# A change to a kernel

A Trainium2 kernel in Tile. Each change is traced through the code before it is run; then its result is given, and at the end why.

## The inputs

From the reference program:

~~~python
D_MODEL = 1024
BATCH = 1
SEQ = 1024
DEPTH = 1
DEC_BATCH = 8
DEC_SEQ = 8
PAST_LEN = 2048
PAGE_SIZE = 128
HEAD_DIM = 64
ATT_WIDTH = D_MODEL // 2
ATT_HEADS = ATT_WIDTH // HEAD_DIM
ATT_KV_HEADS = ATT_HEADS // 4
ATT_GROUP = ATT_HEADS // ATT_KV_HEADS
KV_WIDTH = ATT_KV_HEADS * HEAD_DIM
WINDOW = 128
MLSTM_WIDTH = D_MODEL - ATT_WIDTH
MLSTM_DV = 128
MLSTM_HEADS = MLSTM_WIDTH // MLSTM_DV
MLSTM_DK = MLSTM_DV // 2
MQK_WIDTH = MLSTM_HEADS * MLSTM_DK
MLSTM_CHUNK = 64
MIX_WIDTH = ATT_WIDTH + MLSTM_WIDTH
IN_WIDTH = ATT_WIDTH + 2 * KV_WIDTH + 2 * MQK_WIDTH + 2 * MLSTM_WIDTH + 2 * MLSTM_HEADS
MEM_TOKENS = 256
CROSS_HEADS = 4
CROSS_HEAD_DIM = 64
CROSS_WIDTH = CROSS_HEADS * CROSS_HEAD_DIM
FFN_HIDDEN = -(-(8 * D_MODEL) // (3 * 256)) * 256
FORGET_BIAS = 3.0
EPS = 1e-6
kernel_name = "hymba_swa_sink_mlstm_decoder_step"
~~~

The reference program's inputs, by name, type and shape:

~~~text
x_prompt: float32 [1, 1024, 1024]
x_sample: float32 [8, 8, 1024]
mem_prompt: float32 [1, 256, 1024]
cache_swa_k: float32 [1, 8, 128, 2, 64]
cache_swa_v: float32 [1, 8, 128, 2, 64]
state_mlstm_C: float32 [1, 8, 4, 128, 64]
state_mlstm_n: float32 [1, 8, 4, 64]
state_mlstm_m: float32 [1, 8, 4]
cache_mem_k: float32 [1, 8, 256, 4, 64]
cache_mem_v: float32 [1, 8, 256, 4, 64]
w_in: float32 [1, 1024, 2312]
b_igate: float32 [1, 4]
b_fgate: float32 [1, 4]
attn_sinks: float32 [1, 8]
g_mlstm_head: float32 [1, 512]
w_out: float32 [1, 1024, 1024]
g_mix: float32 [1, 1024]
g_cross: float32 [1, 1024]
g_mem: float32 [1, 1024]
w_cq: float32 [1, 1024, 256]
w_ck: float32 [1, 1024, 256]
w_cv: float32 [1, 1024, 256]
w_co: float32 [1, 256, 1024]
g_ffn: float32 [1, 1024]
w_gate: float32 [1, 1024, 2816]
w_up: float32 [1, 1024, 2816]
w_down: float32 [1, 2816, 1024]
g_final: float32 [1024]
~~~

## The kernel

This version passes the check below. Parts that the changes do not touch are left out, as marked.

~~~python
from contextlib import ExitStack, nullcontext
import numpy as np
import concourse.bass as bass
import concourse.tile as tile
from concourse import mybir
from concourse._compat import with_exitstack
F32 = mybir.dt.float32
F32R = mybir.dt.float32r
AF = mybir.ActivationFunctionType
ALU = mybir.AluOpType
AX = mybir.AxisListType
P = 128
D = 1024
NK = D // P
TP = 1024
TS = 64
T = TP + TS
NB = TP // P
# ... lines 19 to 24 stand in the diff
EPS = 1e-6
NEG = -1.0e30
V_MIX, V_CROSS, V_FFN, V_FIN, V_MEM = 0, 8, 16, 24, 32
V_HEAD, V_BG, V_SINK, V_SROW, V_M0T, V_M0R = 40, 44, 52, 60, 61, 65
V_N = 73
C_ID, C_CAUS, C_CAUSS, C_BM, C_M0, C_M1 = 0, 128, 256, 320, 328, 584
C_N = 840
C_TRI, C_LAST, C_TRIS, C_LASTS = 0, 128, 256, 320
C_GN = 384
@with_exitstack
def tile_hymba_step(
    ctx: ExitStack,
    tc: tile.TileContext,
    xT, memT, win_f, win_a, win_b, wout, wcq, wck, wcv, wco, wgu, wdn,
    vec, cst, cst_g, cst_sw, cst_sel, swa_kT, swa_v, st_C, cm_k, cm_v,
    o_y, o_kp, o_vp, o_Cp, o_mp, o_mk, o_mv, o_ks, o_vs, o_Cs, o_ms,
):
    nc = tc.nc
    V, A, G, TE = nc.vector, nc.scalar, nc.gpsimd, nc.tensor
    kp = ctx.enter_context(tc.tile_pool(name="kp", bufs=1))
    dr = ctx.enter_context(tc.tile_pool(name="dr", bufs=1, space=bass.MemoryType.DRAM))
    mix = ExitStack()
    sl = mix.enter_context(tc.tile_pool(name="sl", bufs=1))
    wp = mix.enter_context(tc.tile_pool(name="wp", bufs=2))
    tp = mix.enter_context(tc.tile_pool(name="tp", bufs=10))
    cp = mix.enter_context(tc.tile_pool(name="cp", bufs=1))
# ... lines 51 to 53 left out
    def slot(tag, shape, dt=F32, name="slot"):
        return (kp if tag in "mzr" else sl).tile([P] + shape, dt, tag=tag, name=name, bufs=BUFS[tag])
# ... lines 56 to 79 left out
    def split(hi, lo, src, scale=None, eng=None):
        if scale is None:
            A.activation(hi, src, AF.Copy)
            (eng or V).tensor_tensor(lo, src, hi.bitcast(F32), ALU.subtract)
        else:
            if eng is V:
                V.tensor_scalar_mul(hi, src, scale)
            else:
                A.activation(hi, src, AF.Copy, scale=scale)
            V.scalar_tensor_tensor(lo, src, scale, hi.bitcast(F32), ALU.mult, ALU.subtract)
    def load_w(src, nk, nf=P, tag=None, eng=None):
        raw = wp.tile([P, nk, nf], F32, tag="wraw", name="wraw", bufs=2)
        for i, a in enumerate(src if isinstance(src, list) else [src]):
            nc.sync.dma_start(raw[:, i * a.shape[1]:(i + 1) * a.shape[1], :], a)
# ... lines 94 to 96 left out
        else:
            hi, lo = slot(tag, [nk, nf], F32R, name="whis"), slot(tag, [nk, nf], F32R, name="wlos")
        split(hi, lo, raw, eng=eng)
        return hi, lo
    def load_ahead(srcs):
        todo, ahead = iter(srcs), []
        def step():
            for src, eng in todo:
                ahead.append(load_w(src, 8, eng=eng))
                break
# ... lines 107 to 113 left out
        mm(out, ahi, blo, False, False, skip)
        return mm(out, alo, bhi, False, stop, skip)
    def gemm_chunk(w, xs, c0, c1, k0=0):
        hi, lo = w
        acc = mmps()
        n = len(xs)
        for k in range(n):
            mm3(acc[:, :c1 - c0], hi[:, k0 + k, :], lo[:, k0 + k, :],
                xs[k][0][:, c0:c1], xs[k][1][:, c0:c1], k == 0, k == n - 1)
        return acc[:, :c1 - c0]
# ... lines 124 to 129 stand in the diff
        xr.append(slot("cm"[k % 2], [T], name="xraw"))
        nc.sync.dma_start(xr[k], xT[k])
        xt = "x" if k < 6 else "z"
        hi, lo = slot(xt, [T], F32R, name="xhi"), slot(xt, [T], F32R, name="xlo")
        split(hi, lo, xr[k], gcol(V_MIX, k), V if k % 2 else A)
        xs.append((hi, lo))
        if k == 0:
            w = load_w(win_f[0], NK)
        if k == 0:
            w1 = load_w(win_f[1], NK)
    nc.sync.dma_start(c, cst)
    sums = []
    for k in range(NK):
        sq = slot("q", [T], name="sq")
        A.activation(sq, xr[k], AF.Square)
        if k % 4 == 0:
            sums.append(sq)
        else:
            (G if k < 4 else V).tensor_tensor(sums[-1], sums[-1], sq, ALU.add)
    rstd = slot("r", [T], name="rstd")
    acc3, acc4 = [scps(), scps(), ops([512])], [mmps() for _ in range(3)]
    for k in range(NK):
        for w_, ac in ((w, acc3), (w1, acc4)):
            for (c0, c1), a in zip(CH, ac):
                last = mm3(a[:, :c1 - c0], w_[0][:, k, :], w_[1][:, k, :],
                           xs[k][0][:, c0:c1], xs[k][1][:, c0:c1], k == 0, k == NK - 1)
    for c0, c1 in CH:
        s_ps = ptps([512])
        with tc.issue_after(last.ins):
            for i in range(2):
                mm(s_ps[:, :c1 - c0], ones, sums[i][:, c0:c1], i == 0, i == 1)
        rstd_from(rstd[:, c0:c1], s_ps[:, :c1 - c0], D)
    kf = slot("q", [T], name="kf")
    kn = cp.tile([P, TS], F32, name="kn")
    khi, klo = slot("c", [T], F32R, name="khi"), slot("c", [T], F32R, name="klo")
    for (c0, c1), a in zip(CH, acc3):
        V.tensor_tensor(kf[:, c0:c1], a[:, :c1 - c0], rstd[:, c0:c1], ALU.mult)
        split(khi[:, c0:c1], klo[:, c0:c1], kf[:, c0:c1])
    M4 = [None] * 4
    M4[2] = slot("m", [T], name="mqk")
    for (c0, c1), a in zip(CH, acc4):
        V.scalar_tensor_tensor(M4[2][:, c0:c1], a[:, :c1 - c0], 0.125, rstd[:, c0:c1], ALU.mult, ALU.mult)
    nc.sync.dma_start(o_kp, kf[:, TP - P:TP])
    V.tensor_copy(kn, kf[:, TP:T])
    rt = small(NB + 1, "rt", 1)
    V.memset(rt, 0.0)
    r_ps = ops([16])
    for b in range(NB + 1):
        m = min(P, T - b * P)
        TE.transpose(r_ps[:m, b:b + 1], rstd[0:1, b * P:b * P + m], ident[0:1, 0:1])
    V.tensor_copy(rt[:, :NB], r_ps[:, :NB])
    V.tensor_copy(rt[:TS, NB:NB + 1], r_ps[:TS, NB:NB + 1])
    vp = slot("c", [NB, P], name="vp")
    vs = cp.tile([TS, P], F32, name="vs")
    gt = small((NB + 1) * 8, "gt", 1)
    G.memset(gt, 0.0)
    gt3 = gt.rearrange("p (b e) -> p b e", e=8)
    mvx = [slot("c", [2, 4, 129], name="mvx") for _ in range(4)]
    mvx.append(cp.tile([P, 1, 4, 129], F32, name="mvs"))
    for i in range(5):
        G.memset(mvx[i][:, :, :, P:P + 1], 1.0)
    def tok_w(src, n, per, tags):
        parts = []
        for k0 in range(0, NK, per):
            tag = tags[k0 // per]
            raw = wp.tile([P, per, n], F32, tag="wraw", name="wrawt", bufs=2)
            nc.sync.dma_start(raw, src[:, k0:k0 + per, :])
            hi, lo = slot(tag[0], [per, n], F32R, name="wthi"), slot(tag[-1], [per, n], F32R, name="wtlo")
            split(hi, lo, raw)
            parts.append((hi, lo))
        return lambda k: (parts[k // per][0][:, k % per, :], parts[k // per][1][:, k % per, :])
    def tok_gemm(w, b, n, src=None):
        src = src or xs
        m = min(P, T - b * P)
        acc = mmps()
        for k in range(NK):
            wh, wl = w(k)
            mm3(acc[:m, :n], src[k][0][:, b * P:b * P + m], src[k][1][:, b * P:b * P + m],
# ... lines 208 to 210 left out
    for b in range(NB + 1):
        acc, m = tok_gemm(wa, b, 264)
        r = rt[:m, b:b + 1]
        if b < NB:
            A.activation(vp[:, b, :], acc[:, 0:P], AF.Copy, scale=r)
        else:
            A.activation(vs, acc[:m, 0:P], AF.Copy, scale=r)
        V.scalar_tensor_tensor(gt3[:m, b, :], acc[:m, P:P + 8], r, vv[:m, V_BG:V_BG + 8],
                               ALU.mult, ALU.add)
        A.activation(mvx[b // 2][:m, b % 2, 0, 0:P], acc[:m, 136:264], AF.Copy, scale=r)
    nc.sync.dma_start(o_vp, vp[:, NB - 1, :])
    wb = tok_w(win_b, 384, 2, ("q", "m", "q", "mc"))
    for b in range(NB + 1):
        acc, m = tok_gemm(wb, b, 384)
# ... lines 225 to 230 stand in the diff
        for i in range(2):
            raw = slot("r", [4, 256], name="memraw")
            nc.sync.dma_start(raw, memT[:, 4 * i:4 * i + 4, :])
            hi, lo = slot("q", [4, 256], F32R, name="memhi"), slot("q", [4, 256], F32R, name="memlo")
            for k in range(4):
                split(hi[:, k, :], lo[:, k, :], raw[:, k, :], gcol(V_MEM, 4 * i + k))
                ms.append((hi[:, k, :], lo[:, k, :]))
            sq = slot("c", [4, 256], name="memsq")
            A.activation(sq, raw, AF.Square)
            for k in range(4):
                if i + k == 0:
                    V.tensor_copy(mss, sq[:, 0, :])
                else:
                    V.tensor_tensor(mss, mss, sq[:, k, :], ALU.add)
        for f in range(2):
# ... lines 246 to 259 left out
            V.tensor_tensor(kvf[:, f, :], acc[:, 0:256], mr, ALU.mult)
            nc.sync.dma_start(o_mk[f], kvf[:, f, :])
        w2 = [load_w(wcv[:, 4 * i:4 * i + 4, :], 4, 256) for i in range(2)]
        for b in range(2):
# ... lines 264 to 268 left out
            A.activation(kvf[:, 2 + b, :], acc[:, 0:256], AF.Copy, scale=mrt[:, b:b + 1])
            nc.sync.dma_start(o_mv[b], kvf[:, 2 + b, :])
    NH = (NB + 1) * 4
# ... lines 272 to 282 left out
    V.scalar_tensor_tensor(ab3, fg, -1.0, fg, ALU.mult, ALU.max)
    e, _ = gtmp(1)
    A.activation(e, ab, AF.Exp, scale=-1.0)
    u, _ = gtmp(2)
    V.tensor_scalar_add(u, e, 1.0)
    d1, _ = gtmp(3)
    V.tensor_scalar_add(d1, u, -1.0)
    V.tensor_tensor(d1, e, d1, ALU.subtract)
    ru, _ = gtmp(4)
    V.reciprocal(ru, u)
    V.tensor_tensor(d1, d1, ru, ALU.mult)
    lnu, _ = gtmp(5)
    A.activation(lnu, u, AF.Ln)
    V.tensor_tensor(d1, d1, lnu, ALU.add)
    lf, lf3 = gtmp(6)
    V.tensor_scalar(lf3, fg, 0.0, None, ALU.min)
    V.tensor_tensor(lf, lf, d1, ALU.subtract)
    NP_ = NB * 4
# ... lines 301 to 303 left out
    bb, _ = gsm("g_b")
# ... lines 305 to 308 left out
    V.tensor_tensor(gg3, gt3[:, :, 0:4], bb.rearrange("p (b h) -> p b h", h=4), ALU.subtract)
# ... lines 310 to 317 left out
    V.reduce_max(gmx, grow, axis=AX.X)
# ... lines 319 to 325 left out
    for h in range(4):
        V.tensor_tensor_scan(mend[:, h::4], glast[:, h::4], blast[:, h::4], 0.0, ALU.max, ALU.add)
# ... lines 328 to 335 left out
    m0b, _ = gsm("g_m0")
# ... lines 337 to 345 left out
    Md = dr.tile([NB, 4 * P], F32, name="Md")
    nc.sync.dma_start(Md.rearrange("b (h t) -> (b h) t", h=4), Mr)
    Mds = dr.tile([1, 4 * TS], F32, name="Mds")
    nc.sync.dma_start(Mds.rearrange("o (h t) -> (o h) t", h=4), Ms)
    Wr, Ws = gr[:NP_, 2], gr[:4, 3, 0:TS]
    A.activation(Wr, Mr, AF.Exp, scale=-1.0, bias=m0r)
    V.tensor_tensor(Ws.rearrange("p (b t) -> p b t", t=8),
                    vv[:4, V_M0R:V_M0R + 8].unsqueeze(2).to_broadcast([4, 8, 8]),
                    Ms.rearrange("p (b t) -> p b t", t=8), ALU.subtract)
    A.activation(Ws, Ws, AF.Exp)
    Wd = dr.tile([NB, 4 * P], F32, name="Wd")
    nc.sync.dma_start(Wd.rearrange("b (h t) -> (b h) t", h=4), Wr)
    Wds = dr.tile([1, 4 * TS], F32, name="Wds")
# ... lines 359 to 362 left out
    Mt, _ = gsm("g_M")
# ... lines 364 to 369 left out
    ML, _ = gsm("g_ML")
# ... lines 371 to 373 left out
    wi, _ = gsm("g_wi")
    V.tensor_tensor(wi, m0b, Mt, ALU.subtract)
    A.activation(wi, wi, AF.Exp)
    wk, _ = gsm("g_wk")
    V.tensor_tensor(wk, gg, ML, ALU.subtract)
    A.activation(wk, wk, AF.Exp)
    wc, _ = gsm("g_wc")
    V.tensor_tensor(wc, m0b, ML, ALU.subtract)
# ... lines 382 to 384 left out
    mt, _ = gsm("g_mt")
    V.tensor_tensor(mt, bb, Mt, ALU.add)
    for b in range(8):
        nc.sync.dma_start(o_ms[b:b + 1, :], mt[b * 8 + 7:b * 8 + 8, NP_:NH])
    emt, _ = gsm("g_em")
    A.activation(emt, mt, AF.Exp, scale=-1.0)
    for i, (wi_, pre) in ((1, (2, 0.125)), (2, (3, None)), (3, (4, None))):
        w = load_w(win_f[wi_], NK)
        t = slot("m", [T], name="mqk")
        M4[(i + 2) % 4] = t
        for c0, c1 in CH:
            acc = gemm_chunk(w, xs, c0, c1)
            if pre is not None:
                V.scalar_tensor_tensor(t[:, c0:c1], acc, pre, rstd[:, c0:c1], ALU.mult, ALU.mult)
            else:
                V.tensor_tensor(t[:, c0:c1], acc, rstd[:, c0:c1], ALU.mult)
# ... lines 401 to 408 left out
    def mlstm_w(src, m):
        wb = tmp([2, m], name="wb")
        for h2 in range(2):
            nc.sync.dma_start(wb[h2 * 64:h2 * 64 + 64],
                              src.rearrange("o (j z t) -> o z j t", z=2, t=m)[:, h2].to_broadcast([64, 2, m]))
        return wb
    def mlstm_head_out(nb, blk, m, c0, junk):
# ... lines 416 to 418 left out
        V.scalar_tensor_tensor(rec[:m], rec[:m], -1.0, rec[:m], ALU.mult, ALU.max)
        V.tensor_tensor(rec[:m], rec[:m], emt[:m, blk * 4:blk * 4 + 4], ALU.max)
        V.reciprocal(rec[:m], rec[:m])
        hh = tmp([4, P], name="hh")
        for z in range(2):
            V.tensor_tensor(hh[:m, z::2], nb[z][:m, :, 0:P],
                            rec[:m, z::2].unsqueeze(2).to_broadcast([m, 2, P]), ALU.mult)
# ... lines 426 to 428 left out
        done = rstd_from(q2[:m], q2[:m], P)
        V.tensor_tensor(hh[:m], hh[:m], q2[:m].unsqueeze(2).to_broadcast([m, 4, P]), ALU.mult)
# ... lines 431 to 433 left out
        for h in range(4):
            A.activation(M4[h][:, c0:c0 + m], ht[:, h, :m], AF.Copy, scale=hg[:, h:h + 1])
        return done
    def mlstm_S(blk, m, c0, bc, caus):
        dd = bc
        G.tensor_tensor(dd[:m], caus.unsqueeze(1).to_broadcast([m, 4, m]), bc[:m], ALU.subtract)
        for h in range(4):
            A.activation(dd[:m, h, :], dd[:m, h, :], AF.Exp, bias=gg[:m, blk * 4 + h:blk * 4 + h + 1])
# ... lines 442 to 445 left out
        S = tmp([4, m], name="S")
        for h2 in range(2):
            V.tensor_tensor(S[:m, h2::2], kq[h2][:m, 0:2 * m].rearrange("p (j t) -> p j t", j=2),
                            dd[:m, h2::2], ALU.mult)
        return S
    def mlstm_kw(blk, m, c0):
# ... lines 452 to 455 left out
        V.tensor_tensor(kw[:m], kt[:m].rearrange("p j (h d) -> p (j h) d", h=2),
                        wk[:m, blk * 4:blk * 4 + 4].unsqueeze(2).to_broadcast([m, 4, 64]), ALU.mult)
        return kw
    def mlstm_sample():
# ... lines 460 to 462 left out
        for i in range(2):
            t = slot("c", [2, 4, 129], name="CS")
            nc.sync.dma_start(t, st_C[:, 2 * i:2 * i + 2])
            CS += [t[:, 0], t[:, 1]]
        S = mlstm_S(NB, TS, TP, bc, c[:TS, C_CAUSS:C_CAUSS + TS])
        wb = mlstm_w(Wds, TS)
        QZ = slot("c", [T], name="QZ")
        G.memset(QZ, 0.0)
        for h in range(4):
            pr = slice((h % 2) * 64, (h % 2) * 64 + 64)
            src = M4[h // 2][pr, TP:T].rearrange("p (a b t) -> p a b t", a=4, b=2)
            for b2 in range(2):
                dst = QZ[b2 * 64:b2 * 64 + 64, h * 256:h * 256 + 320].rearrange("p (a x) -> p a x", x=80)
                V.tensor_tensor(dst[:, :, b2 * 8:b2 * 8 + 8], src[:, :, b2, :],
                                wb[pr, h // 2].rearrange("p (a b t) -> p a b t", a=4, b=2)[:, :, b2, :], ALU.mult)
        kw = mlstm_kw(NB, TS, TP)
        mv = mvx[4][:TS, 0]
        nb, num = mlstm_ps()
        for h in range(4):
            mm(num[h][:TS], S[:TS, h, :], mv[:, h, :], True, False)
            for p in range(4):
                mm(num[h][:TS], QZ[:, h * 256 + p * 64:h * 256 + p * 64 + 64], CS[p][:, h, :], False, p == 3)
        done = mlstm_head_out(nb, NB, TS, TP, S.rearrange("p h t -> p (h t)")[:, 0:P])
# ... lines 486 to 492 left out
        for h in range(4):
            kz = tmp([8, 64], name="kz")
            V.tensor_tensor(kz[:TS], kw[:TS, h:h + 1, :].to_broadcast([TS, 8, 64]),
                            c[:TS, C_BM:C_BM + 8].unsqueeze(2).to_broadcast([TS, 8, 64]), ALU.mult)
            for p2 in range(2):
# ... lines 498 to 500 left out
                for p in (2 * p2, 2 * p2 + 1):
                    V.scalar_tensor_tensor(CS[p][:, h, :], CS[p][:, h, :], wcs[:, p * 4 + h:p * 4 + h + 1],
                                           up[:, (p % 2) * 129:(p % 2) * 129 + 129], ALU.mult, ALU.add)
        for p in range(4):
            nc.sync.dma_start(o_Cs[:, p], CS[p])
        return done
    for blk in range(NB):
        if blk == 4:
            mlstm_sample()
        c0 = blk * P
        bc = tmp([4, P], name="bc")
        nc.sync.dma_start(bc.rearrange("p h t -> p (h t)"), Md[blk:blk + 1, :].to_broadcast([P, 4 * P]))
        S = mlstm_S(blk, P, c0, bc, c[:, C_CAUS:C_CAUS + P])
        kw = mlstm_kw(blk, P, c0)
        mv = mvx[blk // 2][:, blk % 2]
        wb = mlstm_w(Wd[blk:blk + 1, :], P)
        for j in range(2):
            G.tensor_tensor(wb[:, j], M4[j][:, c0:c0 + P], wb[:, j], ALU.mult)
        nb, num = mlstm_ps()
        for j in range(2):
            for h in (2 * j, 2 * j + 1):
                mm(num[h], S[:, h, :], mv[:, h, :], True, False)
            for h in (2 * j, 2 * j + 1):
                pr = slice((h % 2) * 64, (h % 2) * 64 + 64)
                mm(num[h], wb[pr, j], CT[pr, j, :], False, True)
        for j in range(2):
            up = ops([129])
            for h2 in range(2):
                mm(up[h2 * 64:h2 * 64 + 64], kw[:, 2 * j + h2, :], mv[:, 2 * j + h2, :])
# ... lines 530 to 535 stand in the diff
        w = load_w(win_f[5 + j], NK)
        t = slot("q", [T], name="qc")
        qc.append(t)
        for c0, c1 in CH:
            acc = gemm_chunk(w, xs, c0, c1)
            V.tensor_tensor(t[:, c0:c1], acc, rstd[:, c0:c1], ALU.mult)
    nsink = small(8, "nsink", 1)
    V.tensor_scalar_mul(nsink, vv[:, V_SINK:V_SINK + 8], -1.0)
    def softmax_pieces(pieces, mx, nbias, es=None):
        n = len(pieces)
        l = small(4, "l", 2)
        for i, a in enumerate(pieces):
            A.activation(a, a, AF.Exp, scale=0.125, bias=nbias[:, i:i + 1], accum_out=l[:, i:i + 1])
        if es is not None:
            V.tensor_tensor(l[:, 0:n], l[:, 0:n], es, ALU.add)
        V.reciprocal(l[:, 0:n], l[:, 0:n])
        for i, a in enumerate(pieces):
            V.tensor_scalar_mul(a, a, l[:, i:i + 1])
    def swa_sample():
        KT = slot("r", [8, P], name="KT")
# ... lines 556 to 558 left out
        VC = slot("c", [8, P], name="VC")
# ... lines 560 to 563 left out
        msk = [tmp([2, 192], name="msk") for _ in range(2)]
# ... lines 565 to 567 left out
        G.memset(QB, 0.0)
# ... lines 569 to 578 left out
        sp = [tmp([2, 192], name="spS") for _ in range(2)]
        mx = small(4, "mx", 2)
        for p in range(4):
            V.tensor_tensor_reduce(sp[p // 2][:, p % 2, :], sc[p // 2][:, (p % 2) * 192:(p % 2) * 192 + 192],
                                   msk[p // 2][:, p % 2, :], 1.0, -3.0e38, ALU.add, ALU.max, mx[:, p:p + 1])
        sr = vv[:, V_SROW:V_SROW + 1]
        nb_ = small(4, "nb", 2)
        V.tensor_scalar(nb_, mx, 0.125, sr, ALU.mult, ALU.max)
        V.tensor_scalar_mul(nb_, nb_, -1.0)
        es = small(4, "es", 2)
        A.activation(es, nb_, AF.Exp, bias=sr)
        softmax_pieces([sp[p // 2][:, p % 2, :] for p in range(4)], mx, nb_, es)
        PT = [tmp([2, 256], name="PTS") for _ in range(2)]
# ... lines 592 to 607 left out
    def swa_unit(blk, jp):
        k0 = max(0, (blk - 1) * P)
        mask = c[:, C_M0:C_M0 + 256] if blk == 0 else c[:, C_M1:C_M1 + 256]
        qhl = tmp([2, 2, P], F32R, name="qhl")
        qh, ql = qhl[:, 0], qhl[:, 1]
        for j2 in range(2):
            split(qh[:, j2, :], ql[:, j2, :], qc[2 * jp + j2][:, blk * P:blk * P + P])
        sc = [scps(), scps()]
        for j2 in range(2):
            cs = slice(j2 * 256, j2 * 256 + 256)
            for z, (a, b_) in enumerate(((qh, khi), (qh, klo), (ql, khi))):
# ... lines 619 to 621 left out
        sp = [tmp([2, 256], name="sp") for _ in range(2)]
        mx = small(4, "mx", 2)
        for kv in range(2):
            for j2 in range(2):
                i = kv * 2 + j2
                V.tensor_tensor_reduce(sp[kv][:, j2, :], sc[kv][:, j2 * 256:j2 * 256 + 256], mask,
                                       1.0, -3.0e38, ALU.add, ALU.max, mx[:, i:i + 1])
        ns = nsink[:, jp * 4:jp * 4 + 4]
        nb_ = small(4, "nb", 2)
        V.scalar_tensor_tensor(nb_, mx, -0.125, ns, ALU.mult, ALU.min)
        es = small(4, "es", 2)
        V.tensor_tensor(es, nb_, ns, ALU.subtract)
# ... lines 634 to 636 left out
        pp = slot("c", [2, 4, P], name="pp")
        for kb in range(2):
# ... lines 639 to 641 left out
            A.activation(pp[:, kb], pt, AF.Copy)
# ... lines 643 to 646 left out
        for j2 in range(2):
            A.activation(qc[2 * jp + j2][:, blk * P:blk * P + P], o[:, j2], AF.Copy)
    def og(h, next_w):
        w = next_w()
        for c0, c1 in CH:
# ... lines 652 to 654 left out
            V.tensor_tensor(t[:, :n], acc, rstd[:, c0:c1], ALU.mult)
            with tc.issue_after(last_norm.ins):
                A.activation(t[:, :n], t[:, :n], AF.Tanh, scale=0.5)
            V.scalar_tensor_tensor(M4[h][:, c0:c1], t[:, :n], 1.0, M4[h][:, c0:c1], ALU.add, ALU.mult)
            yield
    y = []
    def load_y():
        for k in range(NK):
            t = slot("mz"[k // 4], [T], name="y")
            nc.sync.dma_start(t, xT[k])
            y.append(t)
    class Next:
        def __init__(self, gbase, parts=True, tags="x" * NK, local=False):
            self.g, self.xs, self.ss = gbase, [], slot("r", [T], name="ss")
            self.parts, self.tags, self.local = parts, tags, local
            self.rstd = self.last = None
        def add(self, d, c0, c1, sum_eng=G, last=False):
            if self.parts:
                if len(self.xs) <= d:
                    if self.local:
                        t = slot(self.tags[d], [2, 384], F32R, name="nhl")
                        self.xs.append((t[:, 0], t[:, 1]))
                    else:
                        self.xs.append((slot(self.tags[d], [T], F32R, name="nhi"),
                                        slot(self.tags[d], [T], F32R, name="nlo")))
                cs = slice(0, c1 - c0) if self.local else slice(c0, c1)
                split(self.xs[d][0][:, cs], self.xs[d][1][:, cs], y[d][:, c0:c1], gcol(self.g, d))
            if d == 0:
                A.activation(self.ss[:, c0:c1], y[d][:, c0:c1], AF.Square)
            else:
                if self.parts:
                    sq = tp.tile([P, 384], F32, tag="og", name="sq", bufs=2)
                else:
                    sq = tmp([448], name="sq")
                A.activation(sq[:, :c1 - c0], y[d][:, c0:c1], AF.Square)
                if last:
                    self.last = sq
                else:
                    sum_eng.tensor_tensor(self.ss[:, c0:c1], self.ss[:, c0:c1], sq[:, :c1 - c0], ALU.add)
        def finish(self, chunks):
            if self.rstd is None:
                self.rstd = slot("r", [T], name="rstd")
            for c0, c1 in chunks:
                s_ps = ptps([512])
                mm(s_ps[:, :c1 - c0], ones, self.ss[:, c0:c1], True, self.last is None)
                if self.last is not None:
                    mm(s_ps[:, :c1 - c0], ones, self.last[:, :c1 - c0], False, True)
                self.done = rstd_from(self.rstd[:, c0:c1], s_ps[:, :c1 - c0], D)
    def cat_split(srcs):
        cat = []
        for src in srcs:
            hi, lo = slot("x", [T], F32R, name="chi"), slot("x", [T], F32R, name="clo")
            for c0, c1 in CH:
                split(hi[:, c0:c1], lo[:, c0:c1], src[:, c0:c1])
            cat.append((hi, lo))
        return cat
    def wout_mlstm():
        next_w = load_ahead([(win_f[9 + h], V) for h in range(4)]
                            + [([wout[d + i, :, 4:8, :] for i in range(2)], V) for d in range(0, NK, 2)])
        yield
        for h in range(4):
            yield from og(h, next_w)
        tc.keep_in_program_order(nc.scalar.preload_act_table_set("natural_log_exp_and_others"))
        cat = cat_split(M4)
        load_y()
        for d in range(NK):
            if d % 2 == 0:
                w = next_w()
            for c0, c1 in CH:
                acc = gemm_chunk(w, cat, c0, c1, (d % 2) * 4)
                V.tensor_tensor(y[d][:, c0:c1], y[d][:, c0:c1], acc, ALU.add)
                yield
    fill = wout_mlstm()
    next(fill)
    nfill = [1, 1, 1, 2, 1, 1, 2, 1, 1, 2, 3, 3, 3, 3, 3, 3]
    for u in range(2 * NB):
# ... lines 731 to 736 stand in the diff
        pass
    cat = cat_split(qc)
    nx = Next(V_CROSS, tags="xxxxqqqq", local=True)
    kvhl = slot("c", [4, 256], F32R, name="kvhl")
    kvh, kvl = kvhl[:, 0:2], kvhl[:, 2:4]
    split(kvh, kvl, kvf[:, 0:2])
    xq = [slot("c", [T], name="xq") for _ in range(2)]
    oc = [(slot("c", [T], F32R, name="ohi"), slot("c", [T], F32R, name="olo")) for _ in range(2)]
    QC = []
    att = [([wout[2 * d2 + i, :, 0:4, :] for i in range(2)], G) for d2 in range(4)]
    crq = [(wcq[f], V) for f in range(2)]
    next_w = load_ahead(att + att[:1] + crq + att[1:] + att[:1] + crq + att[1:] + crq)
    def wout_att(d2, c0, c1, parts=True):
        w = next_w()
        for d in (2 * d2, 2 * d2 + 1):
            acc = gemm_chunk(w, cat, c0, c1, (d % 2) * 4)
# ... lines 753 to 758 stand in the diff
            G.memset(QC[0], 0.0)
        for f in range(2):
            w = next_w()
            acc = gemm_chunk(w, nx.xs, 0, c1 - c0)
            if f == 0:
                nx.finish([(c0, c1)])
            V.tensor_tensor(xq[f][:, c0:c1], acc, nx.rstd[:, c0:c1], ALU.mult)
            if c1 == T:
                for h2 in range(2):
                    pr = slice(h2 * 64, h2 * 64 + 64)
                    V.tensor_copy(QC[0][pr, f, :, 2 * f + h2, :],
                                  xq[f][pr, TP:T].rearrange("p (b t) -> p b t", t=8))
    def nmax(dst, src):
        V.tensor_reduce(dst, src, AX.X, ALU.max)
    def cross_unit(pair, f):
# ... lines 774 to 777 left out
        for i in range(2):
            ts = slice(i * P, i * P + P)
            for z, (a, b_) in enumerate(((0, kvh), (0, kvl), (1, kvh))):
# ... lines 781 to 783 left out
        sp = [tmp([2, 256], name="sp") for _ in range(2)]
        for h2 in range(2):
# ... lines 786 to 789 left out
            for i in range(2):
                A.activation(sp[h2][:, i, :], sc[h2][:, i * 256:i * 256 + 256], AF.Exp,
                             scale=0.125, bias=nb_[:, i:i + 1], accum_out=l[:, i:i + 1])
# ... lines 793 to 796 left out
        for kb in range(2):
# ... lines 798 to 802 left out
            A.activation(pp, pt, AF.Copy)
# ... lines 804 to 807 left out
    def cross_sample():
        kts = [slot("x", [2, 2, 256], name="ck") for _ in range(2)]
        vts = [slot("x", [2, 2, 256], name="cv") for _ in range(2)]
        for g in range(2):
# ... lines 812 to 824 left out
            A.activation(sp, sc, AF.Exp, scale=0.125, bias=nb_[:, 0:1], accum_out=l[:, 0:1])
# ... lines 826 to 849 left out
    def load_wo():
        for i in range(2):
            wo.append(load_w(wco[i], NK, tag="q"))
    def co(d, c0, c1):
        acc = gemm_chunk(wo[d // 4], oc, c0, c1, 2 * (d % 4))
        V.tensor_tensor(y[d][:, c0:c1], y[d][:, c0:c1], acc, ALU.add)
    for d2 in range(4):
        wout_att(d2, *CH[0])
    wout_att(0, *CH[1], parts=False)
    cq(*CH[0])
    for d in range(2):
        nx.add(d, *CH[1])
    for f in range(2):
        cross_unit(0, f)
    for d2 in range(1, 4):
        wout_att(d2, *CH[1])
    wout_att(0, *CH[2], parts=False)
    cq(*CH[1])
    for d in range(2):
        nx.add(d, *CH[2])
    for f in range(4):
        cross_unit(1 + f // 2, f % 2)
    for d2 in range(1, 4):
        wout_att(d2, *CH[2])
# ... lines 874 to 878 left out
    rf = slot("r", [T], name="rf")
    yd = dr.tile([2, 4, P, 2, SET], F32, name="yd")
    def ffn_rstd(ci, s_ps):
        ss = rf[:, ci * HC:ci * HC + HC]
        mm(s_ps, ones, ss)
        return rstd_from(ss, s_ps, D)
    for ci, (c0, c1) in enumerate(CX):
        ss = rf[:, c0:c1]
        for d in range(NK):
            co(d, c0, c1)
            if d == 0:
                A.activation(ss, y[d][:, c0:c1], AF.Square)
            else:
                sq = tp.tile([P, 384], F32, tag="og", name="sq", bufs=2)
                A.activation(sq[:, :HC], y[d][:, c0:c1], AF.Square)
                (V if d > 3 else G).tensor_tensor(ss, ss, sq[:, :HC], ALU.add)
            if ci % 2:
                nc.sync.dma_start(yd[ci // 2, d // 2, :, d % 2, :], y[d][:, c1 - SET:c1])
# ... lines 897 to 903 stand in the diff
    hd = dr.tile([2, NP2, P, 4, HC], F32, name="hd")
    def bank(i):
        return fps.tile([P, 512], F32, tag=f"b{i}", name="b")[:, :HC]
    def big(name):
# ... lines 908 to 916 stand in the diff
        e2.tensor_tensor(t4, m2, b21, ALU.subtract)
    def raw(src):
# ... lines 919 to 940 stand in the diff
    def dn_ops(g):
# ... lines 942 to 956 stand in the diff
        for t in todo:
            w = fp.tile([P, 2, 512], F32R, tag="wo", name="wo", bufs=5)
            A.activation(w[:, 0], t, AF.Copy)
            V.tensor_tensor(w[:, 1], t, w[:, 0].bitcast(F32), ALU.subtract)
            ahead.append(w)
            break
    def next_w():
        prep()
        return ahead.pop(0)
    def norm(out, d, z):
        V.scalar_tensor_tensor(out.rearrange("p a c -> p (a c)"), y[d][:, z * SET:z * SET + SET], gcol(V_FFN, d),
                               rf[:, z * SET:z * SET + SET], ALU.mult, ALU.mult)
    def x_first():
        xs = [fp.tile([P, 8, HC], F32, tag="big", name="xs", bufs=8) for _ in range(4)]
        xo = [big("xo") for _ in range(4)]
        for j in range(4):
            norm(xs[j][:, 6:8], j, 0)
            norm(xs[j][:, 4:6], j + 4, 0)
            parts(xo[j], 4, xs[j][:, 4:7])
# ... lines 976 to 982 stand in the diff
        a, b = [y[d].rearrange("p (q c) -> p q c", c=HC) for d in (j, j + 4)]
        norm(a[:, 2:4], j, 1)
        norm(b[:, 2:4], j + 4, 1)
# ... lines 986 to 998 stand in the diff
            return t
        for m in range(2):
            b1 = {z: bank(4 * m + 2 * z) for z in zs}
            kept = {}
            def product(b, i, start, then):
                w = next_w()
                for z in zs:
                    for j in range(4):
# ... lines 1007 to 1012 stand in the diff
                return then
            def result(i, name, scale=1.0):
                def then(z, b):
                    k, h = kept[name, z], S[z][:, i]
                    if m == 0:
                        V.tensor_tensor(h, b, k, ALU.add)
                        A.activation(h, h, AF.Silu, scale=scale)
                    else:
                        V.tensor_tensor(k, b, k, ALU.add)
                        V.scalar_tensor_tensor(h, k, scale, h, ALU.mult, ALU.mult)
                return then
            def last(z, b):
                h = S[z][:, H21]
                if m == 0:
                    A.activation(h, b, AF.Silu, scale=-1.0)
                else:
                    V.scalar_tensor_tensor(h, b, -1.0, h, ALU.mult, ALU.mult)
            def b2():
                return {z: bank(4 * m + 2 * z + 1) for z in zs}
            product(b1, B11, True, save("p1"))
            product(b2(), B21, True, result(H11, "p1"))
# ... lines 1034 to 1058 stand in the diff
            return [bank(i) for i in (4, 5, 0, 3)]
        def product(b, i, start, dd, cc, op=ALU.add, last=False, also=None):
            for q in range(n):
                w = next_w()
                for dp in range(4):
                    mm3(b[dp], w[:, 0, dp * P:dp * P + P], w[:, 1, dp * P:dp * P + P],
                        hs[q][:, 0, i], hs[q][:, 1, i], start and q == 0, q == n - 1, True)
                    if q == n - 1:
                        v = yy[z][dp][:, dd, cc * HC:cc * HC + HC]
# ... lines 1068 to 1076 stand in the diff
        product(b3, N1, True, 1, 1, ALU.subtract)
        product(b1, T3, False, 1, 1, ALU.subtract, last=True)
        product(b3, B22, False, 0, 1, last=True)
        product(b1, T4, False, 1, 0, ALU.subtract, last=True)
    class Final:
        def __init__(self, z):
            self.z, self.n, self.ss = z, [0, 0], [None, None]
        def add(self, d, cc, now=True):
            v = yy[self.z][d // 2][:, d % 2, cc * HC:cc * HC + HC]
            sq = fp.tile([P, HC], F32, tag="kp", name="sq", bufs=5)
            A.activation(sq, v, AF.Square)
            if self.n[cc] == 0:
                self.ss[cc] = sq
            else:
                V.tensor_tensor(self.ss[cc], self.ss[cc], sq, ALU.add)
            self.n[cc] += 1
            if self.n[cc] == NK and now:
                self.out(cc, bank((2, 0)[cc]))
        def out(self, cc, s_ps):
            c0 = self.z * SET + cc * HC
            r = rf[:, c0:c0 + HC]
            mm(s_ps, ones, self.ss[cc])
            rstd_from(r, s_ps, D)
            for dp in range(4):
                for i in range(2):
                    v = yy[self.z][dp][:, i, cc * HC:cc * HC + HC]
# ... lines 1103 to 1134 stand in the diff
    g = np.zeros((P, C_GN), np.float32)
    c[:, C_ID:C_ID + P] = np.eye(P)
    g[:, C_TRI:C_TRI + P] = s[:, None] <= s[None, :]
    g[P - 1, C_LAST:C_LAST + P] = 1.0
    t = np.arange(TS)
    same = (t[:, None] // 8) == (t[None, :] // 8)
    cs = same & (t[:, None] <= t[None, :])
    g[:TS, C_TRIS:C_TRIS + TS] = cs
    g[:TS, C_LASTS:C_LASTS + TS] = same & (t[:, None] % 8 == 7)
    c[:, C_CAUS:C_CAUS + P] = np.where(s[:, None] <= s[None, :], 0.0, NEG)
# ... lines 1145 to 1165 left out
def _pack(i):
# ... lines 1167 to 1185 left out
    def gu(w):
        return w.reshape(2, 4, P, NP2, 2, P).transpose(3, 4, 0, 2, 1, 5)
    g, u = gu(a["w_gate"][0]), gu(a["w_up"][0])
    r["wgu"] = np.ascontiguousarray(np.stack([x[:, f, k] for x in (g, u) for f in range(2) for k in range(2)], 2)
                                    .reshape(NP2, P, 8, 512))
    dn = a["w_down"][0].reshape(NP2, 2, P, 4, 2, P).transpose(0, 4, 1, 2, 3, 5)
    r["wdn"] = np.ascontiguousarray(np.stack([dn[:, d, f] for d in range(2) for f in range(2)], 2)
                                    .reshape(NP2, P, 4, 512))
# ... lines 1194 to 1222 left out
def _unpack(o):
    yy = o["o_y"].reshape(D, T).T
# ... lines 1225 to 1227 left out
    return (
        A_(yy[:TP]).reshape(1, TP, D), A_(yy[TP:]).reshape(8, 8, D),
# ... lines 1230 to 1238 left out
def kernel(**inputs):
    import concourse.bacc as bacc
    from concourse.bass_utils import run_bass_kernel_spmd
# ... lines 1242 to 1250 left out
~~~

## The check

Each version is built for the chip and then run in the instruction-level simulator with its race detector on. The run must end, and the outputs must be finite and agree with the reference within bounds. A version can fail by a data race, a semaphore race, a deadlock, NaN or inf, wrong values, a read of memory that it has not written, or a refusal by the build. The simulator fills memory that was never written with NaN and refuses most reads of bytes that still belong to an earlier tile. Tile gives a tile its slot at its first write; tiles of one tag take their slots in the order in which the code first writes them, while other ready work may be reordered; a deadlock over slots is found when the kernel is built.

## Change 1, to the kernel above

~~~diff
--- before.py
+++ after.py
@@ -19,6 +19,7 @@
 CH = [(0, 384), (384, 768), (768, 1088)]
 FT = 22
 NP2 = FT // 2
+NU = 6
 HC = 272
 SET = 2 * HC
 CX = [(i * HC, i * HC + HC) for i in range(4)]
@@ -124,6 +125,27 @@
     def rstd_from(out, acc, n):
         A.activation(out, acc, AF.Ln, scale=1.0 / n, bias=epsb[:out.shape[0]])
         return A.activation(out, out, AF.Exp, scale=-0.5)
+    sgu = dr.tile([NU, P, 8, 512], F32, name="sgu")
+    def sums_of(a, b):
+        w, t = [x[a:b].rearrange("n p (m e) c -> (n p) m e c", m=2) for x in (wgu, sgu)]
+        r11, r12, r21, r22 = [w[:, :, i] for i in range(4)]
+        s2, s1, s3, s4 = [t[:, :, i] for i in range(4)]
+        return (s1, r21, r22), (s3, r11, r21), (s2, r11, s1), (s4, r12, s2)
+    def make_sums():
+        groups = [sums_of(a, a + 2) for a in range(0, NU, 2)]
+        last = None
+        for i in range(5):
+            for g in groups:
+                if i < 4:
+                    tc.keep_in_program_order(A.dma_start(g[i][0], g[i][1]))
+                if last:
+                    tc.keep_in_program_order(G.dma_start(last[0], last[1], accum_op=ALU.add))
+                if i == 4:
+                    yield
+                    return
+                last = g[i][0], g[i][2]
+                yield
+    presum = make_sums()
     nc.scalar.preload_act_table_set("natural_log_exp_and_others")
     xs, xr = [], []
     for k in range(NK):
@@ -225,6 +247,8 @@
         r = rt[:m, b:b + 1]
         A.activation(mvx[b // 2][:m, b % 2, 1:4, 0:P],
                      acc[:m, 0:384].rearrange("p (h e) -> p h e", h=3), AF.Copy, scale=r)
+        if b == NB:
+            next(presum)
     kvf = slot("c", [4, 256], name="kvf")
     def memory():
         ms, mss = [], tmp([256], name="mss")
@@ -530,6 +554,8 @@
             h = blk * 4 + 2 * j
             V.scalar_tensor_tensor(CT[:, j, :], CT[:, j, :], wc[:, h:h + 1], up, ALU.mult, ALU.add)
         last_norm = mlstm_head_out(nb, blk, P, c0, S[:, 0])
+        if blk % 3 == 1:
+            next(presum)
     nc.sync.dma_start(o_Cp, CT)
     qc = []
     for j in range(4):
@@ -731,6 +757,8 @@
         if u == 0:
             swa_sample()
         swa_unit(u // 2, u % 2)
+        if u % 3 == 0:
+            next(presum)
         for _ in range(nfill[u]):
             next(fill, None)
     for _ in fill:
@@ -753,6 +781,8 @@
             V.tensor_tensor(y[d][:, c0:c1], y[d][:, c0:c1], acc, ALU.add)
             if parts:
                 nx.add(d, c0, c1)
+        if d2 in (1, 3):
+            next(presum, None)
     def cq(c0, c1):
         if c1 == T:
             QC.append(tmp([2, 8, 4, 8], name="QC"))
@@ -897,7 +927,7 @@
         if ci < 2:
             ffn_rstd(ci, ptps([512])[:, :HC])
     mix.close()
-    N1, M2, T3, T4, B21, B22, B11 = range(7)
+    M2, N1, T3, T4, B21, B22, B11 = range(7)
     fp = ctx.enter_context(tc.tile_pool(name="fp", bufs=1, reuse_waits="tile"))
     fps = ctx.enter_context(tc.tile_pool(name="fps", bufs=1, space=bass.MemoryType.PSUM, reuse_waits="tile"))
     sdn = dr.tile([NP2, P, 4, 512], F32, name="sdn")
@@ -908,9 +938,14 @@
         return fp.tile([P, 2, 7, HC], F32R, tag="big", name=name, bufs=8)
     def parts(out, i, src):
         n = src.shape[1]
+        if i == M2:
+            A.activation(out[:, 0, 0:1], src[:, 0:1], AF.Copy, scale=-1.0)
+            V.scalar_tensor_tensor(out[:, 1, 0:1], src[:, 0:1], -1.0, out[:, 0, 0:1].bitcast(F32),
+                                   ALU.mult, ALU.subtract)
+            i, n, src = 1, n - 1, src[:, 1:n]
         A.activation(out[:, 0, i:i + n], src, AF.Copy)
         V.tensor_tensor(out[:, 1, i:i + n], src, out[:, 0, i:i + n].bitcast(F32), ALU.subtract)
-    def diffs(b11, b12, b21, b22, n1, m2, t3, t4, e1=G, e2=G):
+    def diffs(b11, b12, b21, b22, m2, n1, t3, t4, e1=G, e2=G):
         e1.tensor_tensor(n1, b11, b12, ALU.subtract)
         e1.tensor_tensor(t3, b22, b12, ALU.subtract)
         e2.tensor_tensor(m2, n1, b22, ALU.add)
@@ -919,22 +954,26 @@
         t = fp.tile([P, 512], F32, tag="wr", name="wr", bufs=6)
         nc.sync.dma_start(t, src)
         return t
-    def sums(r11, r12, r21, r22, e=V):
+    def sums(r11, r12, r21, r22):
         def new():
             return fp.tile([P, 512], F32, tag="ws", name="ws", bufs=4)
-        s1, m2, s3, s4 = new(), new(), new(), new()
-        e.tensor_tensor(s1, r21, r22, ALU.add)
-        V.scalar_tensor_tensor(m2, s1, -1.0, r11, ALU.mult, ALU.subtract)
-        e.tensor_tensor(s3, r11, r21, ALU.add)
-        V.tensor_tensor(s4, r12, m2, ALU.subtract)
-        return m2, s1, s3, s4
-    def gu_ops(p, zs):
-        for m in range(2):
-            r = [raw(wgu[p, :, 4 * m + i, :]) for i in range(4)]
-            yield r[0]
-            yield r[1]
-            yield from sums(*r, e=V if len(zs) > 1 else G)
-            yield r[3]
+        s1, s2, s3, s4 = new(), new(), new(), new()
+        V.tensor_tensor(s1, r21, r22, ALU.add)
+        V.tensor_tensor(s2, s1, r11, ALU.add)
+        V.tensor_tensor(s3, r11, r21, ALU.add)
+        V.tensor_tensor(s4, r12, s2, ALU.add)
+        return s2, s1, s3, s4
+    def gu_ops(p):
+        for m in (0, 4):
+            if p < NU:
+                for src, i in ((wgu, 0), (wgu, 1), (sgu, 0), (sgu, 1), (sgu, 2), (sgu, 3), (wgu, 3)):
+                    yield raw(src[p, :, m + i, :])
+            else:
+                r = [raw(wgu[p, :, m + i, :]) for i in range(4)]
+                yield r[0]
+                yield r[1]
+                yield from sums(*r)
+                yield r[3]
     def dn_sums(p):
         for i, t in enumerate(sums(*[raw(wdn[p, :, i, :]) for i in range(4)])):
             nc.sync.dma_start(sdn[p, :, i, :], t)
@@ -942,15 +981,20 @@
         for src, i in ((wdn, 0), (wdn, 1), (sdn, 0), (sdn, 1), (sdn, 2), (sdn, 3), (wdn, 3)):
             for p in g:
                 yield raw(src[p, :, i, :])
-    units = ([(p, (z,)) for z in range(2) for p in (0, 1)] + [(p, (0, 1)) for p in range(2, NP2 - 2)]
-             + [(p, (z,)) for z in range(2) for p in (NP2 - 2, NP2 - 1)])
-    downs = [(z, g) for z in range(2) for g in (range(0, 4), range(4, 8), range(8, NP2))]
+    downs = [(0, (0, 1, 2, 3)), (0, (4, 5, 6, 7)), (0, (8, 9, 10)),
+             (1, (7, 8, 9, 10)), (1, (6, 0, 1, 2)), (1, (3, 4, 5))]
+    second = [(0,), (1,), (2,), (3, 4), (5,), ()]
     def all_ops():
-        for p, zs in units:
-            yield from gu_ops(p, zs)
-            if zs[-1] == 1:
-                dn_sums(p)
-        for z, g in downs:
+        for p in range(NU):
+            yield from gu_ops(p)
+        dn = iter(range(NP2))
+        for p in range(NU, NP2):
+            yield from gu_ops(p)
+            for _ in range(3 if p == NP2 - 1 else 2):
+                dn_sums(next(dn))
+        for us, (z, g) in zip(second, downs):
+            for p in us:
+                yield from gu_ops(p)
             yield from dn_ops(g)
     todo, ahead = all_ops(), []
     def prep():
@@ -976,7 +1020,7 @@
         for S in xs:
             diffs(S[:, 6], S[:, 7], S[:, 4], S[:, 5], S[:, 0], S[:, 1], S[:, 2], S[:, 3], G, V)
         for S, t in zip(xs, xo):
-            parts(t, 0, S[:, 0:4])
+            parts(t, M2, S[:, 0:4])
         return xo
     def x_second(j):
         t = big("xo")
@@ -986,13 +1030,14 @@
         parts(t, B11, a[:, 2:3])
         parts(t, B21, b[:, 2:4])
         diffs(a[:, 2], a[:, 3], b[:, 2], b[:, 3], a[:, 0], a[:, 1], b[:, 0], b[:, 1])
-        parts(t, N1, a[:, 0:2])
+        parts(t, M2, a[:, 0:2])
         parts(t, T3, b[:, 0:2])
         return t
     xo = [None, []]
     H21, H22, H11, H12 = range(4)
-    def gate_up(u, p, zs):
-        S = {z: slot("r" if u == 0 else "m", [4, HC], name="h") for z in zs}
+    own = slot("r", [4, HC], name="h")
+    def gate_up(p, zs, S, between=()):
+        between = iter(between)
         def keep(src):
             t = fp.tile([P, HC], F32, tag="kp", name="kp", bufs=5)
             A.activation(t, src, AF.Copy)
@@ -1007,6 +1052,9 @@
                         mm3(b[z], w[:, 0, j * P:j * P + P], w[:, 1, j * P:j * P + P],
                             xo[z][j][:, 0, i], xo[z][j][:, 1, i], start and j == 0, j == 3, True)
                     then(z, b[z])
+                for f in between:
+                    f()
+                    break
             def save(name):
                 def then(z, b):
                     kept[name, z] = keep(b)
@@ -1034,25 +1082,22 @@
             product(b1, M2, False, save("p16"))
             b3 = b2()
             product(b3, N1, True, save("p5"))
-            if u == 0 and m == 0:
-                tc.keep_in_program_order(nc.scalar.preload_act_table_set("natural_log_exp_and_others"))
-                for ci in (2, 3):
-                    ffn_rstd(ci, bank(4 + ci))
             product(b1, T3, False, result(H22, "p5", -1.0))
             product(b3, B22, False, result(H12, "p16"))
             product(b1, T4, False, last)
         for z in zs:
             nc.sync.dma_start(hd[z, p], S[z])
-    def h_parts(z, p, tag):
-        hb, hn = slot(tag, [4, HC], name="hb"), slot(tag, [4, HC], name="hn")
+    def h_parts(z, p):
+        hb, hn = slot("m", [4, HC], name="hb"), slot("m", [4, HC], name="hn")
         nc.sync.dma_start(hb, hd[z, p])
         t = big("ho")
         parts(t, B21, hb[:, 0:3])
         diffs(hb[:, 2], hb[:, 3], hb[:, 0], hb[:, 1], hn[:, 0], hn[:, 1], hn[:, 2], hn[:, 3])
-        parts(t, N1, hn)
+        parts(t, M2, hn)
         return t
     yy = [[None] * 4, [None] * 4]
-    def down(z, hs, done=None, after_first=None):
+    def down(z, hs, done=None, between=()):
+        between = iter(between)
         n = len(hs)
         b1 = [bank(i) for i in (1, 2, 6, 7)]
         def second():
@@ -1068,9 +1113,10 @@
                         V.tensor_tensor(v, v, b[dp], op)
                         if last and done:
                             done(2 * dp + dd, cc)
+            for f in between:
+                f()
+                break
         product(b1, B11, True, 0, 0)
-        if after_first:
-            after_first()
         product(second(), B21, True, 0, 0, last=True)
         product(b1, M2, False, 0, 1)
         b3 = second()
@@ -1103,32 +1149,40 @@
                     V.scalar_tensor_tensor(v, v, gcol(V_FIN, 2 * dp + i), r, ALU.mult, ALU.mult)
                 nc.sync.dma_start(o_y[2 * dp:2 * dp + 2, :, c0:c0 + HC].rearrange("d p c -> p d c"),
                                   yy[self.z][dp][:, :, cc * HC:cc * HC + HC])
-    def load_yy(z, tag):
+    def load_yy(z):
         for dp in range(4):
-            yy[z][dp] = slot(tag, [2, SET], name="yy")
+            yy[z][dp] = slot("z", [2, SET], name="yy")
             nc.sync.dma_start(yy[z][dp], yd[z, dp])
+    def second_rstd():
+        tc.keep_in_program_order(nc.scalar.preload_act_table_set("natural_log_exp_and_others"))
+        for ci in (2, 3):
+            ffn_rstd(ci, bank(4 + ci))
     prep()
     xo[0] = x_first()
-    for u, (p, zs) in enumerate(units):
-        gate_up(u, p, zs)
-        if u < 2:
-            xo[1] += [x_second(2 * u), x_second(2 * u + 1)]
-    load_yy(0, "z")
-    hs = [h_parts(0, p, "m") for p in downs[0][1]]
-    tc.keep_in_program_order(nc.scalar.preload_act_table_set("natural_log_exp_and_others"))
+    for p in range(NU):
+        S = own if p == 0 else slot("m", [4, HC], name="h")
+        gate_up(p, (0,), {0: S}, [lambda: None] * 3 + [second_rstd] if p == 0 else ())
+        if p < 4:
+            xo[1].append(x_second(p))
+    for p in range(NU, NP2):
+        gate_up(p, (0, 1), {z: slot("m", [4, HC], name="h") for z in range(2)})
     fin = [Final(0), Final(1)]
+    load_yy(0)
     def first_final():
+        tc.keep_in_program_order(nc.scalar.preload_act_table_set("natural_log_exp_and_others"))
         for cc in range(2):
-            fin[0].out(cc, bank((3, 0)[cc]))
+            fin[0].out(cc, bank((5, 0)[cc]))
+        load_yy(1)
+    hs = [[] for _ in downs]
+    def prepare(i):
+        return [lambda p=p: hs[i].append(h_parts(downs[i][0], p)) for p in downs[i][1]]
     for i, (z, g) in enumerate(downs):
-        ahead_of = downs[i + 1] if i + 1 < len(downs) else None
-        now, hs = hs, []
-        if ahead_of:
-            hs = [h_parts(ahead_of[0], p, "m" if i < 3 else "z") for p in ahead_of[1]]
-        if i == 3:
-            load_yy(1, "m")
-        down(z, now, (lambda d, cc: fin[0].add(d, cc, False)) if i == 2 else fin[1].add if i == 5 else None,
-             first_final if i == 3 else None)
+        for p in second[i]:
+            gate_up(p, (1,), {1: own}, [first_final] if p == 3 else prepare(i))
+        if i == 5:
+            tc.keep_in_program_order(nc.scalar.preload_act_table_set("natural_log_exp_and_others"))
+        down(z, hs[i], (lambda d, cc: fin[0].add(d, cc, False)) if i == 2 else fin[1].add if i == 5 else None,
+             prepare(5) if i == 4 else ())
 def _consts():
     s = np.arange(P)
     c = np.zeros((P, C_N), np.float32)
~~~

### Trace

1. The hunks, in order.
- `NU = 6` is added.
- `sgu`, a DRAM tile [6, 128, 8, 512], is added with the generator `make_sums` (ACT copies, Pool accumulating DMAs). `next(presum)` is placed in four loops.
- `M2` and `N1` trade indices. `parts` negates slot M2, and `diffs` swaps two parameters.
- `sums` returns s2 where it returned m2, all on VectorE. `gu_ops` reads `sgu` for p < 6.
- `units` is replaced by a new order: `downs`, `second` and `all_ops`.
- `gate_up` and `down` take `between` callbacks; `own` is a long-lived tile of tag r. `h_parts` uses tag m, `load_yy` uses z, and `first_final` uses banks 5 and 0.

2. Shapes of the presum. `x[a:b]` is [2,128,8,512], and the rearrange gives [256,2,4,512]. n steps by 128·4096 elements and p by 4096, so (n p) merges. `w[:, :, i]` is [256,2,512], equal on both sides. `wgu` chunk 4m+e becomes (m,e), and `gu_ops` reads `m + i` with m in (0, 4): the same chunks. The pieces are in DRAM, F32, with no cast. The Trainium skill ties accumulate to the Pool queue, which is where `G.dma_start(..., accum_op=ALU.add)` is issued. The copies go out on ACT, which is legal for plain DMA.

3. Do the stages build the right sums? Round 0: s1 = r21, then += r22. Round 1: s3 = r11, += r21. Round 2: s2 = r11, += s1. Round 3: s4 = r12, += s2. The accumulate for a group is issued one step after its copy. Group 0's `s2 += s1` comes at step 8, and group 0's `s1 += r22` came at step 2.

4. The Trainium skill warns that an accumulating DMA beside another access of the same bytes loses data unless the earlier semaphore is waited for. Here the destination, and s1 or s2 as sources, are slices of the Tile-tracked `sgu`. Copy to accumulate is a tracked write-after-write, and s1 to s2 a tracked read-after-write; these get semaphores. `wgu` is never written.

5. Is the generator driven to its end? There are 12 yields in rounds 0 to 3 and one more in round 4 after the last accumulate: 13. Calls: b == NB gives 1; blk 1, 4, 7 give 3; u = 0, 3, 6, 9, 12, 15 give 6; total 10, so no bare `next` exhausts it. `wout_att` with d2 in (1, 3) gives 2 per chunk, 6 over three chunks. The 13th falls in the second chunk and the rest use a default. All of `sgu` is traced before the FFN reads it.

6. Signs. Old m2 = -(s1) - r11; new s2 = s1 + r11. Old s4 = r12 - m2 equals new r12 + s2. On the activation side `parts` writes hi = -src and lo = `src * -1 - hi`, so the M2 product keeps its value. t4 = `m2 - b21` reads the un-negated scratch, as it must.

7. Indices. M2, N1, T3, T4 = 0..3. `x_first` passes S[0]=m2, S[1]=n1 and calls `parts(t, M2, S[:, 0:4])`: slot 0 is negated and slots 1..3 come from src 1..3. `x_second` has a[0]=m2, a[1]=n1, so `parts(t, M2, a[:, 0:2])` fills 0 and 1, and T3 onward comes from b. `h_parts` passes hn[0]=m2, hn[1]=n1. n1 is written before m2 reads it.

8. Weight order. `gu_ops` yields r11, r12, s2, s1, s3, s4, r22; the products run B11, B21, M2, N1, T3, B22, T4. Both branches agree. `dn_sums` stores s2, s1, s3, s4 into `sdn`, matching `down`. The count of `dn_sums` is 2+2+2+2+3 = 11 = NP2, all before the first `dn_ops`.

9. Consumers against the generator: p = 0..5 for z = 0, then 6..10 for both, then each `second[i]` followed by `downs[i]`. `all_ops` zips the same lists. `dn_ops` walks `p in g` in the order in which `prepare` appended `hs[i]`. `hd[1,5]` is written in i = 4 before `prepare(5)` reads it in `down(4)`; `hd[1,0..2]` precede `prepare(4)`.

10. Are callbacks all run? A gate has 14 products, and `prepare` has at most 4 callbacks. `down` shows B11, B21, M2, then N1, T3, B22, T4, enough for three. For p = 0 the fourth callback is `second_rstd`, after N1: the removed block's own spot. It uses banks 6 and 7, while z = 0 uses 0, 1 and later 4, 5. `x_second(0)`, which reads rf of z = 1, follows.

11. Slots of `big` (8). `x_first`: 4 xs + 4 xo; four `x_second` tiles replace xs. After p = 10 xo[0] dies, leaving xo[1] (4) + hs[0] (4) = 8. hs[1] is made in the gate after `down(0)`, so 4 are free; likewise hs[2] (3), hs[3] and hs[4]. hs[5] comes in `down(4)`, after `gate_up(5, (1,))` ended xo[1]: 4 + 3. Would a fixed rotation land on xo[1]? Tile takes from a free pool, so the longer life of xo[1] blocks nothing.

12. Tags m, z, r. `y` already occupies 4 m and 4 z tiles. p = 1 needs one m tile: `x_second(0)` frees y[0] first, and so on. p = 6..10 take two each, and `h_parts` takes two. `load_yy(0)` needs four z after all `x_second` calls. `load_yy(1)` follows the two `fin[0].out`, the last readers of yy[0]. `BUFS` is left out, but `own` takes an r tile beside `rf`, as the old u = 0 tile did, and no later r request is printed. Its rewrites after `nc.sync.dma_start(hd[z, p], S[z])` are tracked.

13. Tag kp (5) and banks. At `first_final` in gate 3, two sums of fin[0] and p1 are live: 3. Banks 5 and 0 were last used in `down(2)`; gate z = 1 uses 2, 3, 6, 7. ACT table changes between Silu and Ln/Exp occur as at the old u = 0. `wr` holds four raws in the late branch, all consumed before the next four; `ws` likewise.

14. No fault is found. The riskiest new access is the chain of accumulating DMAs on `sgu`; the tracked DRAM tile closes it, with `last = g[i][0], g[i][2]` ordering each add after its copy. What remains is the builder's view of DRAM-to-DRAM accumulation and the unseen `BUFS`. The forecast is a pass.

Verdict before the run: it passes the check (chance of passing: 82 in 100).

### Result

The version passed the check. It also gave the right result on a Trainium2 chip.

## Why change 1 passed

A near version produced NaN or inf:

~~~text
NonfiniteError: hd_6164 has 139264 nan elements, 100%
~~~

From that version to this one:

~~~diff
--- before.py
+++ after.py
@@ -984,4 +984,5 @@
     downs = [(0, (0, 1, 2, 3)), (0, (4, 5, 6, 7)), (0, (8, 9, 10)),
              (1, (7, 8, 9, 10)), (1, (6, 0, 1, 2)), (1, (3, 4, 5))]
+    second = [(0,), (1,), (2,), (3, 4), (5,), ()]
     def all_ops():
         for p in range(NU):
@@ -992,6 +993,7 @@
             for _ in range(3 if p == NP2 - 1 else 2):
                 dn_sums(next(dn))
-        for p, (z, g) in zip(range(NU), downs):
-            yield from gu_ops(p)
+        for us, (z, g) in zip(second, downs):
+            for p in us:
+                yield from gu_ops(p)
             yield from dn_ops(g)
     todo, ahead = all_ops(), []
@@ -1095,5 +1097,6 @@
         return t
     yy = [[None] * 4, [None] * 4]
-    def down(z, hs, done=None):
+    def down(z, hs, done=None, between=()):
+        between = iter(between)
         n = len(hs)
         b1 = [bank(i) for i in (1, 2, 6, 7)]
@@ -1111,4 +1114,7 @@
                         if last and done:
                             done(2 * dp + dd, cc)
+            for f in between:
+                f()
+                break
         product(b1, B11, True, 0, 0)
         product(second(), B21, True, 0, 0, last=True)
@@ -1163,18 +1169,19 @@
     fin = [Final(0), Final(1)]
     load_yy(0)
+    def first_final():
+        tc.keep_in_program_order(nc.scalar.preload_act_table_set("natural_log_exp_and_others"))
+        for cc in range(2):
+            fin[0].out(cc, bank((5, 0)[cc]))
+        load_yy(1)
+    hs = [[] for _ in downs]
+    def prepare(i):
+        return [lambda p=p: hs[i].append(h_parts(downs[i][0], p)) for p in downs[i][1]]
     for i, (z, g) in enumerate(downs):
-        hs = []
-        between = [lambda p=p: hs.append(h_parts(z, p)) for p in g]
-        if i == 3:
-            def first_final():
-                tc.keep_in_program_order(nc.scalar.preload_act_table_set("natural_log_exp_and_others"))
-                for cc in range(2):
-                    fin[0].out(cc, bank((5, 0)[cc]))
-                load_yy(1)
-            between.append(first_final)
-        gate_up(i, (1,), {1: own}, between)
+        for p in second[i]:
+            gate_up(p, (1,), {1: own}, [first_final] if p == 3 else prepare(i))
         if i == 5:
             tc.keep_in_program_order(nc.scalar.preload_act_table_set("natural_log_exp_and_others"))
-        down(z, hs, (lambda d, cc: fin[0].add(d, cc, False)) if i == 2 else fin[1].add if i == 5 else None)
+        down(z, hs[i], (lambda d, cc: fin[0].add(d, cc, False)) if i == 2 else fin[1].add if i == 5 else None,
+             prepare(5) if i == 4 else ())
 def _consts():
     s = np.arange(P)
~~~

The easiest place to break was the read of `hd[1, 5]`. `gate_up` sends `S[z]` to `hd[z, p]` only after all its products, while its `between` callbacks run among them. So a callback of `gate_up(5, (1,), ...)` must not read `hd[1, 5]`.

The near version did exactly that. At i = 5 its `between` held `h_parts(z, p)` for p = 3, 4, 5, and these ran inside `gate_up(i, (1,), {1: own}, between)` with i = 5. The load of `hd[1, 5]` was thus traced before any write to it. The message reports 139264 NaN elements, 100%. One `hd[z, p]` slice is 128 · 4 · 272 = 139264, so the read in the message covers exactly one slice, none of it written, which fits. That it is `hd[1, 5]` follows from the code; the message gives only `hd_6164`.

Here `second = [(0,), (1,), (2,), (3, 4), (5,), ()]` moves gate 5 to i = 4, and `prepare(5) if i == 4 else ()` hands the three `h_parts` to `down`, traced after gate 5 has stored. `all_ops` walks the same `second`, so the weights stay in step. The deciding rule is from the code and the stated check: Tile orders a read only behind writes already traced, and never-written memory is NaN.

The trace in hindsight. The forecast was right. Step 9 decided it: "`hd[1,5]` is written in i = 4 before `prepare(5)` reads it in `down(4)`", the very order the near version lacked. One slip is found, in step 1: `next(presum)` stands in three loops, and the fourth place is the function `wout_att`, after its loop over `d`; step 5 counts the calls rightly. Recounted: 12 + 1 = 13 yields and 10 bare calls; 2+2+2+2+3 = 11 `dn_sums`; 8 `big` tiles at most; banks 6 and 7 for `second_rstd`.

Step 14 ranked the accumulating DMAs on `sgu` as riskiest; they held, and the near version broke at `hd` instead. Step 12 rests on `BUFS`, which is left out. The result settles both doubts: the build takes the DRAM-to-DRAM accumulation and the slots suffice. The run on the chip was right too.

To carry over. When work is moved into callbacks inside a producing loop, check for the last unit that each callback's DRAM read is traced after the call that stores that slice, since the store here comes at the end of the call.
